# A change to a kernel

A Trainium2 kernel in raw Bass. Each change is traced through the code before it is run; then its result is given, and at the end why.

## The inputs

From the reference program:

~~~python
D_MODEL = 1024
BATCH = 1
SEQ = 512
DEPTH = 2
SSM_GROUP = 16
N_GROUPS = D_MODEL // SSM_GROUP
SSM_STATE = 64
N_HEADS = 16
HEAD_DIM = D_MODEL // N_HEADS
ATTN_DIM = N_HEADS * HEAD_DIM
D_FF = 4 * D_MODEL
Q_BLOCK = 128
N_A_LAYERS = DEPTH // 2
N_B_LAYERS = DEPTH - N_A_LAYERS
RMS_EPS = 1e-6
DT_MIN = 1e-3
DT_MAX = 1e-1
DEPTH_2 = 1
MEM_LEN = 256
DIFF_HEADS = 8
DIFF_HEAD_DIM = 64
DIFF_V_DIM = 2 * DIFF_HEAD_DIM
DIFF_QK_WIDTH = DIFF_HEADS * 2 * DIFF_HEAD_DIM
DIFF_WIDTH = DIFF_HEADS * DIFF_V_DIM
CONV_WIDTH = D_MODEL
CONV_K = 3
MEM_HEADS = 4
MEM_HEAD_DIM = 256
MEM_WIDTH = MEM_HEADS * MEM_HEAD_DIM
N_BRANCH = 3
D_FF_2 = 4 * D_MODEL
NORM_EPS = 1e-6
MASK_VALUE = -1e30
SPLIT_SIZES = (DIFF_QK_WIDTH, DIFF_QK_WIDTH, DIFF_WIDTH, 3 * CONV_WIDTH, MEM_WIDTH, N_BRANCH * D_MODEL)
SPLIT_POINTS = tuple(int(v) for v in np.cumsum(SPLIT_SIZES)[:-1])
PROJ_WIDTH = int(sum(SPLIT_SIZES))
_drawn_inputs = setup_inputs
def setup_inputs(seed=0):
    out = dict(first_inputs(seed))
    for name, value in second_inputs(seed + 1).items():
        if name != "x":
            out[name + "_2"] = value
    return out
def setup_inputs(seed=0):
    import zlib
    import numpy as np
    out = dict(_drawn_inputs(seed))
    spreads = {}
    factors = {'ssm_a_re': 64.0,
     'norm_mem_g_2': 8.0,
     'q_norm_g_2': 6.577,
     'k_norm_g_2': 6.163,
     'lam_k1_2': 2.997,
     'lam_q2_2': 24.141,
     'lam_k2_2': 64.0,
     'subln_g_2': 11.855,
     'mq_norm_g_2': 8.0,
     'mk_norm_g_2': 8.0,
     'norm_mlp_g_2': 3.802}
    for name, (base, spread) in spreads.items():
        noise = np.random.default_rng([zlib.crc32(name.encode()), seed]).standard_normal(out[name].shape)
        drawn = base * np.exp(spread * noise) if base else spread * noise
        out[name] = __import__('jax').numpy.asarray(drawn.astype(out[name].dtype))
    for name, factor in factors.items():
        out[name] = (out[name] * factor).astype(out[name].dtype)
    return out
~~~

## The kernel

This version passes the check below. Parts that the changes do not touch are left out, as marked.

~~~python
import math
from contextlib import ExitStack
import numpy as np
import concourse.bass as bass
from concourse import mybir
F32 = mybir.dt.float32
F32R = mybir.dt.float32r
ACT = mybir.ActivationFunctionType
ALU = mybir.AluOpType
AX = mybir.AxisListType
P = 128
D = 1024
L = 512
KC = D // P
TB = L // P
# ... lines 16 to 35 left out
STAGES = [("glu", 16)]
# ... lines 37 to 44 left out
FIRST, COUNT, NSLAB = {}, dict(STAGES), 0
for _n, _c in STAGES:
    FIRST[_n] = NSLAB
    NSLAB += _c
RAW = 4
MEM_SLABS, MEM_PAIRS, MEM_ROWS = 16, 8, 4
VECS = ["mlp0", "mix1", "kv", "mlp1", "final", "mix_2", "memg", "mlp_2", "cw0", "cw1", "cw2", "bg0", "bg1", "bg2"]
COLS = ["bf", "qg", "kg", "sub", "mq0", "mq1", "mk0", "mk1", "sgn"]
# ... lines 53 to 55 left out
class Slab:
    def __init__(self, at, idx, it, body):
        self.at, self.idx, self.it, self.body = at, idx, it, body
    def done(self, d=0):
        n = self.at + d + 1
        return n if self.it is None else self.it * self.body + n
    def raw_full(self, d=0):
        n = 16 * ((self.at + d) // RAW + 1)
        return n if self.it is None else self.it * (16 * self.body // RAW) + n
# ... lines 65 to 70 stand in the diff
    def up(self, sem, by=1):
        self.n[sem] = self.n.get(sem, 0) + by
        return self.now(sem)
    def now(self, sem, d=0):
        n = self.n.get(sem, 0) + d
        return n if self.it is None or not self.per.get(sem) else self.it * self.per[sem] + n
def loop(eng, cnt, times, per):
    before = {s: cnt.n.get(s, 0) for s in per}
    with eng.Fori(0, times) as it:
        cnt.it, cnt.per = it, per
        yield it
        cnt.it, cnt.per = None, {}
# ... lines 83 to 85 left out
def slabs(eng, cnt, name, per, body=4, peel=0):
    first, count = FIRST[name], COUNT[name]
# ... lines 88 to 99 left out
def two_blocks(nc, a):
    ctx = ExitStack()
    base = 16512
    KB = 1024
    def at(name, off, shape, dt=F32):
        return nc.alloc_sbuf_tensor_at(name, [P] + list(shape), dt, offset=base + off)
# ... lines 106 to 111 left out
    XH, XL = at("x_hi", P1 * KB, [KC, L], F32R), at("x_lo", (P1 + 16) * KB, [KC, L], F32R)
    AH, AL = at("a_hi", P2 * KB, [KC, L], F32R), at("a_lo", (P2 + 16) * KB, [KC, L], F32R)
    QH, QL = at("q_hi", P3 * KB, [KC, L], F32R), at("q_lo", (P3 + 16) * KB, [KC, L], F32R)
    KH, KL = at("k_hi", P4 * KB, [KC, L], F32R), at("k_lo", (P4 + 16) * KB, [KC, L], F32R)
    VH2, VL2 = at("v2_hi", P2 * KB, [TB, D], F32R), at("v2_lo", (P2 + 16) * KB, [TB, D], F32R)
    NE = TB * (TB + 1) // 2 * P
# ... lines 118 to 127 left out
    D_E = [at(f"dif_e{i}", (48 + 5 * i) * KB, [NE]) for i in range(2)]
# ... lines 129 to 145 left out
    S = ss("ssm_s", G * NK * 4, [G, NK])
# ... lines 147 to 181 left out
    RB = sm("rms", [L])
    T, T2, SQ, ACC, PSQ = (sm(n, [L]) for n in ("t", "t2", "sq", "acc", "psq"))
    VAL = at("val", (P2 + 28) * KB, [L])
    ident = sm("ident", [P])
    onesr, bo64 = sm("ones", [P], F32R), sm("ones64", [P], F32R)
# ... lines 187 to 193 stand in the diff
    vec = {n: VECT[:, i, :] for i, n in enumerate(VECS)}
    col = {n: COLT[:, i:i + 1] for i, n in enumerate(COLS)}
    lamv = at("lam_v", (P4 + 31) * KB, [4 * HD])
    mx, sums, rs = sm("mx", [2, TB]), sm("sums", [2, TB]), sm("rs", [2, TB])
    lam2, nlam, epsc = sm("lam2", [2]), sm("nlam", [1]), sm("epsc", [len(PERS) + 1])
    vec["final_mix"] = sm("final_mix", [KC])[:]
    MBUF = (T, VAL, at("val2", (P2 + 24) * KB, [L]), at("val3", (P2 + 30) * KB, [L]))
# ... lines 201 to 213 left out
    with ctx:
        LIN = [pb("lin0"), pb("lin1")]
# ... lines 216 to 219 left out
        TRP = ctx.enter_context(nc.psum_tensor("tr", [P, 2 * 512], F32))
        TR = [TRP[:, 0:512], TRP[:, 512:1024], pb("tr2")]
        AUX = TR[2]
# ... lines 223 to 237 left out
        s_used, s_evac = sem("slab_used"), sem("slab_evac")
        s_x, s_hid = sem("x_ready"), sem("hid_ready")
        s_t, s_h = sem("t_ready"), sem("h_ready")
# ... lines 241 to 243 left out
        s_ss, s_ms, s_v, s_rt = sem("sumsq_ready"), sem("meansq_ready"), sem("var_ready"), sem("root_ready")
        s_sig, s_sq, s_tp = sem("sig_ready"), sem("square_ready"), sem("transposed")
        s_const = sem("consts_ready")
        s_sqh = sem("square_hi")
# ... lines 248 to 251 left out
        s_ph, s_pl, s_o, s_oh = sem("probs_hi"), sem("probs_lo"), sem("attn_out"), sem("attn_hi")
# ... lines 253 to 279 left out
        def _(sp):
# ... lines 281 to 320 left out
            def z_load(h):
                sp.wait_ge(s_zd[h], 16 * CH)
                sp.dma_start(ZB[:, h * KC // ZP:(h + 1) * KC // ZP, :],
                             a["z"][h * D // ZP:(h + 1) * D // ZP].rearrange("(n p) t -> p n t", p=P)).then_inc(s_zb[h], 16)
# ... lines 325 to 340 left out
            def forget_rows(pair, par):
# ... lines 342 to 347 left out
                for r, (dst, src) in enumerate(((FQB, FPH), (FQB, FPL), (FKB, FNH), (FKB, FNL))):
                    sp.dma_start(dst[f + r:f + r + 1, par, :].bitcast(F32), src[h:h + 1, :].bitcast(F32)).then_inc(s_frow[par], 16)
            qkv0 = FIRST["fox_qkv"]
            first, last = (qkv0 + 6) // RAW * RAW, -(-(qkv0 + 30) // RAW) * RAW
# ... lines 352 to 367 left out
        def _(pe):
            c = Counts()
            def linear(sl, xh, xl, cols=L, mid=None, ready=None, mid_at=3):
                b = (sl.at) % 2
                pe.wait_ge(s_lo, sl.done())
                if sl.at >= 2:
                    pe.wait_ge(s_evac, sl.done(-2))
                out = LIN[b][:, 0:cols]
# ... lines 376 to 382 stand in the diff
                    nc.tensor.matmul(out, WH[:, b, w], xl[:, k, 0:cols], start=False, stop=False)
                    last = nc.tensor.matmul(out, WL[:, b, w], xh[:, k, 0:cols], start=False, stop=(k == KC - 1))
                last.then_inc(s_used, 1)
            def mean_square(cols=L, wait=True):
                pe.wait_ge(s_ss, c.up(s_ss))
                nc.tensor.matmul(AUX[:, 0:cols], onesd, ACC[:, 0:cols], start=True, stop=True).then_inc(s_ms, 1)
            def chunks(n=KC, per=1):
                x0 = c.now(s_x)
                c.up(s_x, n)
                return lambda k: x0 + per * (k + 1)
            def stage(name, xh, xl, cols=L, ready=None, norm=False, mid=None, mid_at=3):
                first = ready is not None
                second = None
                for sl in slabs(pe, c, name, {}, peel=int(first)):
# ... lines 397 to 401 left out
                    first = False
            mem_at = [0]
            def memory(n):
                for i in range(mem_at[0], mem_at[0] + n):
                    slab, k = divmod(i, KC)
                    pair, half = divmod(slab, 2)
                    bank = MB_OF[pair]
                    if k == 0:
                        pe.wait_ge(s_mw[slab % RAW], 16 * (slab // RAW + 1))
# ... lines 411 to 468 left out
            def within(b):
                pe.wait_ge(s_mt[b % 2], 16 * CH * (b // 2 + 1))
                if WB[b] in MB_OF:
                    pe.wait_ge(s_mread, max(p for p in range(MEM_PAIRS - 1) if MB_OF[p] is WB[b]) + 1)
# ... lines 473 to 505 left out
            def glu_part(sl, chunks_of):
# ... lines 507 to 513 left out
                if chunks_of[-1] == KC - 1:
                    last.then_inc(s_used, 1)
# ... lines 516 to 523 left out
            def mlp(name):
                ready = chunks()
                hid0 = c.now(s_hid)
                buf = [(AH, AL), (QH, QL)]
                for part in ("up0", "up1", "down0", "up2", "down1", "up3", "down2", "down3"):
                    q = int(part[-1])
                    if part[:-1] == "up":
                        stage(f"{name}.{part}", XH, XL, L, ready, True)
                        ready = None
# ... lines 533 to 537 left out
            def to_keys(name, xh, xl, cols=L, blocks=TB, first=None, behind=None):
                def turn(t, x_seen):
                    pe.wait_ge(s_x, x_seen)
                    for b in range(blocks):
                        last = nc.tensor.transpose(TR[0][:, b * P:(b + 1) * P], t[:, b * P:(b + 1) * P], ident[:])
                    last.then_inc(s_tp, 1)
                before = None
                for sl in slabs(pe, c, name, {s_x: 4}, peel=1):
# ... lines 546 to 552 stand in the diff
                    c.up(s_x)
                def last_turn():
                    pe.wait_ge(s_evac, FIRST[name] + COUNT[name])
                    turn(T2, c.now(s_x, -1))
                return last_turn
            stage("fox_f", AH, AL, L, chunks(2 * KC, 2))
# ... lines 559 to 580 left out
            def causal_values(out, vh, vl, ph, pl, cols):
                for kb in range(TB):
# ... lines 583 to 585 left out
                    dst = out[:, kb * P:L]
# ... lines 587 to 619 left out
            def fox_o_part(sl, chunks_of):
# ... lines 621 to 630 left out
                if chunks_of[-1] == KC - 1:
                    last.then_inc(s_used, 1)
# ... lines 633 to 669 left out
            for i in range(2, COUNT["fox_o"]):
                linear(Slab(FIRST["fox_o"] + i, i, None, 0), QH, QL)
            mlp("mlp2")
            def final_mean_squares():
                pe.wait_ge(s_xcomb, 1)
                nc.tensor.matmul(AUX[:], onesd, SQ[:], start=True, stop=True).then_inc(s_ms, 1)
                nc.tensor.matmul(TR[1][:], onesd, ACC[:], start=True, stop=True).then_inc(s_ms, 1)
            def square_sums(out, ones, hi, start=True, stop=True):
# ... lines 678 to 697 stand in the diff
                    for i, qb in enumerate(bank):
                        n, q = (qb + 1) * P, slice(qb * P, (qb + 1) * P)
                        nc.tensor.matmul(CS[qb], QH[rows, h, q], KH[rows, h, 0:n], start=(i == 0), stop=False)
                        nc.tensor.matmul(CS[qb], QH[rows, h, q], KL[rows, h, 0:n], start=False, stop=False)
                        nc.tensor.matmul(CS[qb], QL[rows, h, q], KH[rows, h, 0:n], start=False, stop=False)
# ... lines 703 to 705 left out
                    last.then_inc(s_sc, 1)
            dif_x0 = c.now(s_x)
            def first_scores():
                pe.wait_ge(s_x, dif_x0 + 2 * KC + 1)
                dif_scores(0, 0)
# ... lines 711 to 718 stand in the diff
                square_sums(AUX, onesr, HSQH)
            for h in range(DH):
                linear(Slab(FIRST["conv"] + 3 * h, 3 * h, None, 0), XH, XL, mid=head_mean_square if h else tail, mid_at=2 if h else 3)
                linear(Slab(FIRST["conv"] + 3 * h + 1, 3 * h + 1, None, 0), XH, XL)
                if h == 0:
                    pe.wait_ge(s_x, c.now(s_x))
                causal_transposes(D_E[0])
# ... lines 726 to 766 left out
            def mem_scores(h):
                for qb in range(TB):
                    q = slice(qb * P, (qb + 1) * P)
                    for j in range(2):
                        ch = 2 * h + j
                        nc.tensor.matmul(MS[qb], KH[:, ch, q], MKH[:, ch, :], start=(j == 0), stop=False)
                        nc.tensor.matmul(MS[qb], KH[:, ch, q], MKL[:, ch, :], start=False, stop=False)
                        last = nc.tensor.matmul(MS[qb], KL[:, ch, q], MKH[:, ch, :], start=False, stop=(j == 1))
# ... lines 775 to 787 stand in the diff
                if h + 1 < MH:
                    pe.wait_ge(s_x, mem_x0 + 2 * (h + 2))
                    mem_scores(h + 1)
                for qb in range(TB):
                    pe.wait_ge(s_p, c.up(s_p))
                    for kb in range(MB):
                        last = nc.tensor.transpose(TR[kb][:, qb * P:(qb + 1) * P], M_E[:, qb, kb * P:(kb + 1) * P], ident[:])
# ... lines 795 to 812 left out
        def _(act):
            c = Counts()
            def split_hi(sl):
                if sl.at + 2 >= NSLAB: return
                b, r = (sl.at + 2) % 2, (sl.at + 2) % RAW
                act.wait_ge(s_raw[r], sl.raw_full(2))
                if sl.at >= 0:
                    act.wait_ge(s_used, sl.done())
                nc.scalar.activation(WH[:, b, :], raw[:, r, :], ACT.Copy).then_inc(s_hi, 1)
            def f32(ap):
                return ap.bitcast(F32)
            def hi(dst, src, scale=1.0):
                nc.scalar.activation(dst, src, ACT.Copy, scale=scale).then_inc(s_h, 1)
            def root(y, ms, per=D, ready=s_ms):
                act.wait_ge(ready, c.up(ready))
                i = PERS.index(per) if per else len(PERS)
                nc.scalar.activation(y, ms, ACT.Abs_reciprocal_sqrt, bias=epsc[:, i:i + 1]).then_inc(s_rt, 1)
                c.up(s_rt)
            def root_and_half_square(y, ms, t, per):
                root(y, ms, per)
                act.wait_ge(s_rt, c.now(s_rt))
                nc.scalar.activation(t, y, ACT.Square, scale=0.5 ** 0.5).then_inc(s_rt, 1)
                c.up(s_rt)
            act.dma_start(T2[:, 0:5 * G], a["ssm_s"]).then_inc(s_in[0], 16)
# ... lines 837 to 840 left out
            for dst, name in ((Cre, "c_re"), (Cim, "c_im")):
                act.dma_start(dst[:], a[name]).then_inc(s_in[4], 16)
# ... lines 843 to 846 left out
            for h in range(2):
                g = slice(h * G // 2, (h + 1) * G // 2)
                nc.scalar.activation(USQ[:, g, :], U[:, g, :], ACT.Square).then_inc(s_usq, 1)
            def mem_read(p):
# ... lines 851 to 855 left out
                nc.scalar.activation(mem_stage[p], MB_OF[p][:], ACT.Copy).then_inc(s_mread, 1)
            top, bot = slice(0, NS), slice(NS, P)
            act.wait_ge(s_pow, 1)
            for first, x, y in ((0, XT, YT), (1, XTP, YTP)):
                if first:
                    act.wait_ge(s_in[2], 16)
                    act.wait_ge(s_me, 16)
                    for k in range(KC):
                        nc.scalar.activation(ME[:, k, :], ME[:, k, :], ACT.Copy, scale=vec["memg"][:, k:k + 1]).then_inc(s_mex, 1)
                j = slice(first, first + CH)
                nc.scalar.activation(x[top], LR[top, j, :], ACT.Copy).then_inc(s_xt, 1)
                nc.scalar.activation(x[bot], LI[bot, j, :], ACT.Copy).then_inc(s_xt, 1)
                nc.scalar.activation(y[top], LI[top, j, :], ACT.Copy, scale=-1.0).then_inc(s_xt, 1)
# ... lines 869 to 941 left out
            def mlp(name, next_gain, squares=False):
                buf = (AH, QH)
# ... lines 944 to 962 left out
            def keys(name, dst, blocks=TB, behind=None):
                for sl in slabs(act, c, name, {s_tp: 4}, peel=int(behind is not None)):
                    split_hi(sl)
                    if behind is not None and sl.idx == 0:
                        behind()
                    act.wait_ge(s_tp, c.up(s_tp))
                    hi(dst[:, 0:blocks, bass.ds(sl.chunk() * P, P)], TR[0][:, 0:blocks * P].rearrange("p (b d) -> p b d", b=blocks))
# ... lines 970 to 975 left out
            def fox_q_hi(j):
                act.wait_ge(s_evac, fox_slab(j).done())
                for par in range(2):
                    hi(FQB[HALF[par], par, :], T[HALF[par], :])
                    nc.scalar.activation(FQA[HALF[par], par, :], T[HALF[par], :], ACT.Copy).then_inc(s_dup, 1)
            def fox_k_hi(j):
                act.wait_ge(s_evac, fox_slab(j).done())
                for par in range(2):
                    hi(FKA[HALF[par], par, :], T[HALF[par], :])
                    nc.scalar.activation(FKA[HALF[1 - par], par, :], T[HALF[par], :], ACT.Copy).then_inc(s_dup, 1)
# ... lines 986 to 993 left out
            def causal_exps(E, comp=0):
                for bank in BANKS:
                    act.wait_ge(s_mx, c.up(s_mx))
                    for qb in bank:
                        nc.scalar.activation(E[:, E_OFF[qb]:E_OFF[qb] + (qb + 1) * P], CS[qb], ACT.Exp, bias=mx[:, comp, qb:qb + 1],
                                             accum_out=sums[:, comp, qb:qb + 1]).then_inc(s_e, 1)
            def causal_hi(dst):
                act.wait_ge(s_tp, c.up(s_tp))
                for bank, n in ((0, L), (1, L), (2, 2 * P)):
                    nc.scalar.activation(dst[:, bank * L:bank * L + n], TR[bank][:, 0:n], ACT.Copy).then_inc(s_ph, 1)
            FOLD = (SQ, PSQ)
            def fox_fold(par):
                act.wait_ge(s_o, c.up(s_o))
                nc.scalar.activation(FOLD[par][0:HD, :], TR[0][HD:P, :], ACT.Copy).then_inc(s_fold, 1)
            def fox_out(par, ch):
                act.wait_ge(s_sum, 2 * ch + par + 1)
                nc.scalar.activation(QH[HALF[par], ch, :], ACC[HALF[par], :], ACT.Copy).then_inc(s_oh, 1)
# ... lines 1011 to 1040 left out
            def residual_hi(name, g):
                for sl in slabs(act, c, name, {}):
                    split_hi(sl)
                    act.wait_ge(s_evac, sl.done())
                    hi(row(XH, sl.chunk()), row(R, sl.chunk()), gain(g, sl.chunk()))
            act.wait_ge(s_v, c.up(s_v))
            nc.scalar.activation(lam2[:], lam2[:], ACT.Exp).then_inc(s_rt, 1)
            c.up(s_rt)
            residual_hi("fox_o", "mlp1")
            act.wait_ge(s_gfm, 1)
            mlp("mlp2", (("final_mix", XH),), True)
# ... lines 1052 to 1082 stand in the diff
            for h in range(DH):
                conv = [Slab(FIRST["conv"] + 3 * h + i, 3 * h + i, None, 0) for i in range(3)]
                if h:
                    causal_exps(D_E[1], 1)
                    root_and_half_square(ACC[:], AUX[:], T2[:], 2 * HD)
                    dif_out(h - 1)
                split_hi(conv[0])
                split_hi(conv[1])
                causal_hi(D_PH)
                if h + 1 < DH:
                    causal_exps(D_E[0], 0)
                split_hi(conv[2])
                act.wait_ge(s_t, c.up(s_t))
                hi(KH[:, h, :], CY[:, h, :])
                act.wait_ge(s_o, c.up(s_o))
                nc.scalar.activation(HSQH[:], TR[0][:], ACT.Square).then_inc(s_sqh, 1)
                nc.scalar.activation(SQ[:], TR[0][:], ACT.Square).then_inc(s_sqh, 1)
                nc.scalar.activation(T[:], TR[0][:], ACT.Copy).then_inc(s_oh, 1)
            root_and_half_square(ACC[:], AUX[:], T2[:], 2 * HD)
            dif_out(DH - 1)
            def memory_in(i):
                if i == 0:
                    act.wait_ge(s_evac, FIRST["conv"] + COUNT["conv"])
                    act.wait_ge(s_o, c.now(s_o))
                    act.wait_ge(s_mst, 16 * MEM_PAIRS)
                    act.dma_start(MX[:], a["mem"]).then_inc(s_memin, 16)
                    for h in range(MH):
# ... lines 1110 to 1114 left out
            def mixed(name, b):
                for sl in slabs(act, c, name, {s_mg: 2}, peel=1):
                    split_hi(sl)
                    if sl.idx % 2 == 0:
                        act.wait_ge(s_evac, sl.done())
                        nc.scalar.activation(SQ[:], T[:], ACT.Sigmoid, bias=gain(b, sl.chunk(2))).then_inc(s_sig, 1)
# ... lines 1121 to 1130 left out
            def conv_out():
                act.wait_ge(s_krt, 1)
                for sl in slabs(act, c, "conv_o", {s_mg: 2, s_kt: 1, s_km: 1, s_kn: 1}):
                    split_hi(sl)
                    h = sl.chunk(4)
                    if sl.idx % 2 == 0:
                        act.wait_ge(s_evac, sl.done())
                        nc.scalar.activation(SQ[:], T[:], ACT.Sigmoid, bias=gain("bg1", sl.chunk(2))).then_inc(s_sig, 1)
                    else:
                        c.up(s_mg)
                    if sl.idx % 4 == 0:
                        act.wait_ge(s_kt, c.up(s_kt))
                        nc.scalar.activation(KSQ[:], heads(KR, h), ACT.Square).then_inc(s_ksq, 1)
                    if sl.idx % 4 == 1:
                        for mb in range(MB):
                            v = bass.ds(h * 2 * P, 2 * P) if not isinstance(h, int) else slice(2 * h * P, 2 * (h + 1) * P)
                            nc.scalar.activation(MVH[:, mb, v], VR[:, mb, v], ACT.Copy, scale=KEYR[:, mb:mb + 1]).then_inc(s_vhi, 1)
                    if sl.idx % 4 == 2:
                        act.wait_ge(s_km, c.up(s_km))
                        nc.scalar.activation(KACC[:], AUX[:, 0:ML], ACT.Abs_reciprocal_sqrt, bias=epsc[:, 1:2]).then_inc(s_kroot, 1)
                    if sl.idx % 4 == 3:
                        act.wait_ge(s_kn, c.up(s_kn))
                        nc.scalar.activation(heads(MKH, h), heads(KR, h), ACT.Copy).then_inc(s_khi, 1)
            conv_out()
            def mem_exps():
                for qb in range(TB):
                    if qb % 2 == 0:
# ... lines 1158 to 1164 stand in the diff
                for kb in range(MB):
                    nc.scalar.activation(M_PH[:, kb, :], TR[kb][:], ACT.Copy).then_inc(s_ph, 1)
                if h + 1 < MH:
                    mem_exps()
                split_hi(Slab(FIRST["mem_g"] + 2 * h + 1, 2 * h + 1, None, 0))
                for j in range(2):
                    act.wait_ge(s_o, c.up(s_o))
                    nc.scalar.activation(KH[:, 2 * h + j, :], MO[j][:], ACT.Copy).then_inc(s_oh, 1)
            act.wait_ge(s_evac, FIRST["mem_g"] + COUNT["mem_g"])
# ... lines 1174 to 1182 left out
        def _(dve):
            c = Counts()
            TT, STT, TS = nc.vector.tensor_tensor, nc.vector.scalar_tensor_tensor, nc.vector.tensor_scalar
# ... lines 1186 to 1190 left out
            def split_lo(sl):
                if sl.at + 2 >= NSLAB: return
                b, r = (sl.at + 2) % 2, (sl.at + 2) % RAW
                dve.wait_ge(s_hi, sl.done(2))
                TT(WL[:, b, :], raw[:, r, :], f32(WH[:, b, :]), ALU.subtract).then_inc(s_lo, 1)
            def lo(dst, src, h, ready, scale=1.0):
                dve.wait_ge(s_h, c.up(s_h))
                STT(out=dst, in0=src, scalar=scale, in1=f32(h), op0=ALU.mult, op1=ALU.subtract).then_inc(ready, 1)
                c.up(ready)
# ... lines 1200 to 1204 left out
            def split_read():
                dve.wait_ge(s_x, c.now(s_x))
# ... lines 1207 to 1213 left out
            def minus_inv_rms(y, ms, cols, per):
                t = T2[:, 0:cols]
                dve.wait_ge(s_rt, c.up(s_rt, 2))
                after(STT(out=t, in0=ms, scalar=EPS * per / D, in1=t, op0=ALU.add, op1=ALU.mult))
                after(STT(out=y, in0=t, scalar=-1.5, in1=y, op0=ALU.add, op1=ALU.mult))
# ... lines 1219 to 1363 left out
            def mlp(name, next_gain):
                hid = ((AH, AL), (QH, QL))
                for part in ("up0", "up1", "down0", "up2", "down1", "up3", "down2", "down3"):
# ... lines 1367 to 1369 left out
                    for sl in slabs(dve, c, f"{name}.{part}", {s_t: 4, s_h: 4, s_hid: 4} if up else {s_h: 4 * len(next_gain), s_x: 4 * len(next_gain)} if last else {}, peel=int(part == "up0")):
                        dve.wait_ge(s_used, sl.done())
                        n = sl.chunk()
                        if up:
                            first = part == "up0" and sl.idx == 0
# ... lines 1375 to 1395 left out
            def keys(name, rb, h, l, cols=L, blocks=TB, behind=None):
                for sl in slabs(dve, c, name, {s_h: 4, s_x: 4}, peel=int(behind is not None)):
                    dve.wait_ge(s_used, sl.done())
                    TT((T, T2)[sl.idx % 2][:, 0:cols], LIN[sl.at % 2][:, 0:cols], rb, ALU.mult).then_inc(s_evac, 1)
                    split_lo(sl)
                    if behind is not None and sl.idx == 0:
                        behind()
                    s = bass.ds(sl.chunk() * P, P)
                    lo(l[:, 0:blocks, s], TR[0][:, 0:cols].rearrange("p (b d) -> p b d", b=blocks), h[:, 0:blocks, s], s_x)
# ... lines 1405 to 1453 left out
            def causal_max(comp=0):
# ... lines 1455 to 1471 left out
            def fox_sum(par):
                dve.wait_ge(s_fold, c.up(s_fold))
                dve.wait_ge(s_x, c.now(s_x))
                TT(ACC[HALF[par], :], TR[0][0:HD, :], FOLD[par][0:HD, :], ALU.add).then_inc(s_sum, 1)
            def fox_out(par, ch):
                dve.wait_ge(s_oh, c.up(s_oh))
                TT(QL[HALF[par], ch, :], ACC[HALF[par], :], f32(QH[HALF[par], ch, :]), ALU.subtract).then_inc(s_x, 1)
# ... lines 1479 to 1511 left out
            def residual(name, g):
                for sl in slabs(dve, c, name, {s_h: 4, s_x: 4}):
                    n = sl.chunk()
                    dve.wait_ge(s_used, sl.done())
                    TT(row(R, n), row(R, n), LIN[sl.at % 2][:], ALU.add).then_inc(s_evac, 1)
# ... lines 1517 to 1538 left out
            dve.wait_ge(s_gfm, 1)
            mlp("mlp2", (("final_mix", XH, XL),))
            dve.wait_ge(s_xsum, 1)
            STT(out=SQ[:], in0=ACC[:], scalar=EPS, in1=PSQ[:], op0=ALU.mult, op1=ALU.add).then_inc(s_xcomb, 1)
            split_lo(Slab(FIRST["dif_q"], 0, None, 0))
            inv_root(RB[:], AUX[:], T2[:], EPS * EPS)
# ... lines 1545 to 1579 stand in the diff
                refine(PSQ[:], TR[1][:], ACC[:], EPS)
            keys("dif_v", RB[:], VH2, VL2, behind=behind_first_values)
            def dif_probs():
                dve.wait_ge(s_e, c.up(s_e, 2 * TB))
                after(nc.vector.reciprocal(rs[:], sums[:]))
                after(TS(rs[:, 1, :], rs[:, 1, :], nlam[:], None, ALU.mult))
# ... lines 1586 to 1590 left out
            def dif_norm():
                minus_inv_rms(ACC[:], AUX[:], L, 2 * HD)
                dve.wait_ge(s_oh, c.up(s_oh))
                STT(out=T[:], in0=T[:], scalar=col["sub"], in1=ACC[:], op0=ALU.mult, op1=ALU.mult).then_inc(s_t, 1)
# ... lines 1595 to 1597 left out
            for h in range(DH):
# ... lines 1599 to 1604 left out
                dve.wait_ge(s_used, conv[0].done())
                TT(u, LIN[conv[0].at % 2][:], RB[:], ALU.mult).then_inc(s_evac, 1)
# ... lines 1607 to 1609 left out
                dve.wait_ge(s_used, conv[1].done())
                dve.wait_ge(s_evac, conv[0].done())
                TT(u, LIN[conv[1].at % 2][:], u, ALU.mult).then_inc(s_evac, 1)
# ... lines 1613 to 1621 left out
                dve.wait_ge(s_used, conv[2].done())
                TT(y, LIN[conv[2].at % 2][:], y, ALU.mult).then_inc(s_evac, 1)
                split_lo(conv[2])
                dve.wait_ge(s_evac, conv[2].done())
                TT(y, y, RB[:], ALU.mult).then_inc(s_t, 1)
# ... lines 1627 to 1630 left out
            def mixed(name, first=False):
                per = {s_sig: 2, s_mg: 2}
                for sl in slabs(dve, c, name, per):
                    dve.wait_ge(s_used, sl.done())
                    if sl.idx % 2 == 0:
                        split_read()
                        TT(T[:], LIN[sl.at % 2][:], RB[:], ALU.mult).then_inc(s_evac, 1)
# ... lines 1638 to 1641 left out
                    if first:
                        TT(row(M, n), LIN[sl.at % 2][:], SQ[:], ALU.mult).then_inc(s_evac, 1)
# ... lines 1644 to 1647 left out
                    TT(T2[:], LIN[sl.at % 2][:], SQ[:], ALU.mult).then_inc(s_evac, 1)
                    split_lo(sl)
                    dve.wait_ge(s_evac, sl.done())
                    TT(row(M, n), row(M, n), T2[:], ALU.add).then_inc(s_mg, 1)
# ... lines 1652 to 1660 left out
            def conv_out():
                for sl in slabs(dve, c, "conv_o", {s_sig: 2, s_mg: 2, s_kroot: 1, s_khi: 1, s_vhi: 2, s_step: 3}):
                    dve.wait_ge(s_used, sl.done())
                    h, n = sl.chunk(4), sl.chunk(2)
                    if sl.idx % 2 == 0:
                        split_read()
                        TT(T[:], LIN[sl.at % 2][:], RB[:], ALU.mult).then_inc(s_evac, 1)
                    else:
                        dve.wait_ge(s_sig, c.up(s_sig))
                        TT(T2[:], LIN[sl.at % 2][:], SQ[:], ALU.mult).then_inc(s_evac, 1)
                    split_lo(sl)
                    if sl.idx % 2:
                        dve.wait_ge(s_evac, sl.done())
                        TT(row(M, n), row(M, n), T2[:], ALU.add).then_inc(s_mg, 1)
# ... lines 1675 to 1677 left out
                    if sl.idx % 4 == 1:
                        for mb in range(MB):
                            v = bass.ds(h * 2 * P, 2 * P) if not isinstance(h, int) else slice(2 * h * P, 2 * (h + 1) * P)
                            dve.wait_ge(s_vhi, c.up(s_vhi))
                            STT(out=MVL[:, mb, v], in0=VR[:, mb, v], scalar=KEYR[:, mb:mb + 1], in1=f32(MVH[:, mb, v]),
                                op0=ALU.mult, op1=ALU.subtract).then_inc(s_mkv, 1)
# ... lines 1684 to 1692 left out
                    if sl.idx % 4 == 3:
                        dve.wait_ge(s_khi, c.up(s_khi))
                        TT(heads(MKL, h), heads(KR, h), f32(heads(MKH, h)), ALU.subtract).then_inc(s_mkv, 2)
            conv_out()
            def mem_max():
# ... lines 1698 to 1703 left out
            def mem_gate(i):
                sl = Slab(FIRST["mem_g"] + i, i, None, 0)
                dve.wait_ge(s_used, sl.done())
                TT(MG[i][:], LIN[sl.at % 2][:], RB[:], ALU.mult).then_inc(s_evac, 1)
                split_lo(sl)
            def mem_probs():
                dve.wait_ge(s_e, c.up(s_e, TB))
# ... lines 1711 to 1717 stand in the diff
                mem_gate(2 * h)
                if h + 1 < MH:
                    mem_max()
                for kb in range(MB):
                    dve.wait_ge(s_ph, c.up(s_ph))
                    i = TT(M_PL[:, kb, :], TR[kb][:], f32(M_PH[:, kb, :]), ALU.subtract)
                i.then_inc(s_pl, 1)
                mem_gate(2 * h + 1)
                for j in range(2):
                    dve.wait_ge(s_oh, c.up(s_oh))
                    TT(KL[:, 2 * h + j, :], MO[j][:], f32(KH[:, 2 * h + j, :]), ALU.subtract).then_inc(s_x, 1)
                    c.up(s_x)
            for n in range(KC):
                sl = Slab(FIRST["mem_o"] + n, n, None, 0)
                dve.wait_ge(s_used, sl.done())
# ... lines 1733 to 1735 left out
                TT(T2[:], LIN[sl.at % 2][:], MG[n][:], ALU.mult).then_inc(s_evac, 1)
                split_lo(sl)
                dve.wait_ge(s_evac, sl.done())
                TT(M[:, n, :], M[:, n, :], T2[:], ALU.add).then_inc(s_mg, 1)
# ... lines 1740 to 1746 left out
        def _(pool):
            c = Counts()
            g_ = nc.gpsimd
# ... lines 1750 to 1783 left out
            def lag_zero(b):
                pool.wait_ge(s_kp, 2 * (b + 1))
                lag0 = KP[0:GC, b % 2, :, CH - 1, :]
                g_.tensor_tensor(lag0, lag0, DK[0:GC, b * GB:(b + 1) * GB, :], ALU.add).then_inc(s_kd, 1)
# ... lines 1788 to 1790 left out
            for b in range(BATCHES):
# ... lines 1792 to 1802 left out
                g_.tensor_tensor(clb, clb, TC[:], ALU.add).then_inc(s_cl, 1)
# ... lines 1804 to 1811 left out
            for n in range(KC):
                pool.wait_ge(s_t, c.up(s_t))
                square_sum(R[:, n, :], n)
            pool.sem_inc(s_ss, 1)
            def residual_squares(stage):
                for n in range(KC):
                    pool.wait_ge(s_evac, FIRST[stage] + n + 1)
# ... lines 1819 to 1827 left out
            residual_squares("fox_o")
            for n in range(1, KC):
                pool.wait_ge(s_xq, 2 * (n + 1))
                for total, squares in ((PSQ, XQG), (ACC, XQ)):
                    after(g_.tensor_tensor(total[:], squares[:, 0, :] if n == 1 else total[:], squares[:, n, :], ALU.add))
# ... lines 1833 to 1840 stand in the diff
            pool.wait_ge(s_memin, 16)
            for n in range(KC):
                square_sum(MX[:, n, :], n, ML, MSQ)
            pool.sem_inc(s_ss, 1)
            for n in range(COUNT["mem_q"]):
                square_lo(SQH)
            residual_squares("merge_o")
TWO_PI = (6.28125, float(np.float32(0.0019350051879882812)), float(np.float32(2 * math.pi - 6.28125 - 0.0019350051879882812)))
def kernel(**inputs):
# ... lines 1850 to 1858 left out
        up, down = cols(w1), [cols(w2[q * D:(q + 1) * D]) for q in range(QUARTERS)]
# ... lines 1860 to 1883 left out
    def col(v):
# ... lines 1885 to 1919 left out
~~~

## The check

Each version is built for the chip and then run in the instruction-level simulator with its race detector on. The run must end, and the outputs must be finite and agree with the reference within bounds. A version can fail by a data race, a semaphore race, a deadlock, NaN or inf, wrong values, a read of memory that it has not written, or a refusal by the build. The simulator fills memory that was never written with NaN and refuses most reads of bytes that still belong to an earlier tile.

## Change 1, to the kernel above

~~~diff
--- before.py
+++ after.py
@@ -65,6 +65,9 @@
     def chunk(self, per=1):
         n = self.idx // per
         return n if self.it is None else self.it * (self.body // per) + n
+QK = 16
+def mean_at(i):
+    return max(KC * (i + 1) + KC - 1, 2 * KC + KC - 1 + 7 * i)
 class Counts:
     def __init__(self):
         self.n, self.it, self.per = {}, None, {}
@@ -187,7 +190,7 @@
     onesd = onesr[:].bitcast(F32)
     ones_build = RB[:, P:3 * P].rearrange("p (i n) -> p i n", i=2)
     bo16 = PSQ[:, 0:P]
-    SQL = at("sq_lo", 198 * KB, [L], F32R)[:]
+    SQL = at("sq_lo", 198 * KB, [L], F32R)
     SQH, HSQH = at("sq_hi", (P2 + 4) * KB, [L], F32R), at("head_sq_hi", 58 * KB, [L], F32R)
     maskr, identr = sm("mask_r", [P], F32R), sm("ident_r", [P], F32R)
     VECT, COLT = sm("vecs", [len(VECS), KC]), sm("cols", [len(COLS)])
@@ -376,7 +379,10 @@
                 for k in range(KC):
                     if ready is not None:
                         pe.wait_ge(s_x, ready(k))
-                    if k == mid_at and mid is not None:
+                    if isinstance(mid, dict):
+                        if k in mid:
+                            mid[k]()
+                    elif k == mid_at and mid is not None:
                         mid()
                     w = slice(k * P, (k + 1) * P)
                     nc.tensor.matmul(out, WH[:, b, w], xh[:, k, 0:cols], start=(k == 0), stop=False)
@@ -546,7 +552,7 @@
                     def mid():
                         pe.wait_ge(s_evac, sl.done(-1))
                         turn((T, T2)[(sl.idx + 1) % 2], c.now(s_x, -1))
-                    linear(sl, xh, xl, cols, mid if before else first, mid_at=3 if before else 5)
+                    linear(sl, xh, xl, cols, mid if before else first)
                     if behind is not None and before is None:
                         behind()
                     before = sl
@@ -678,20 +684,26 @@
                 pe.wait_ge(s_sqh, c.up(s_sqh, 2))
                 nc.tensor.matmul(out[:], ones[:], hi[:], start=start, stop=False)
                 pe.wait_ge(s_sq, c.up(s_sq))
-                nc.tensor.matmul(out[:], ones[:], SQL, start=False, stop=stop).then_inc(s_ms, 1)
-            def head_norm(name, ones, xh, xl, group=1, ready=None, first=None, before_last=None):
-                def means(i):
-                    out = AUX if i != 1 or ready is None else TR[0]
-                    square_sums(out, ones, SQH, i % group == 0, i % group == group - 1)
-                for i in range(COUNT[name]):
-                    late = i == 1 and ready is not None
-                    mid = first if i == 0 else final_mean_squares if late else (lambda: means(i - 1))
-                    if before_last is not None and i == COUNT[name] - 1:
+                nc.tensor.matmul(out[:], ones[:], SQL[:], start=False, stop=stop).then_inc(s_ms, 1)
+            def qk_mean(i):
+                return lambda: square_sums((AUX, TR[0])[i % 2], bo64, SQH)
+            def query_keys(ready, before_last):
+                for n in range(QK):
+                    mids = {mean_at(i) % KC: qk_mean(i) for i in range(QK) if mean_at(i) // KC == n}
+                    if n == 1:
+                        mids[3] = final_mean_squares
+                    if n == QK - 1:
                         before_last()
-                    linear(Slab(FIRST[name] + i, i, None, 0), xh, xl, mid=mid, ready=None if i else ready, mid_at=3 if late else 5)
-                    if late:
-                        means(0)
-                return lambda: means(COUNT[name] - 1)
+                    linear(Slab(FIRST["dif_q"] + n, n, None, 0), XH, XL, mid=mids, ready=None if n else ready)
+                return {mean_at(QK - 1) % KC: qk_mean(QK - 1)}
+            def mem_queries(before_last):
+                def mean(i):
+                    return {KC - 1: lambda: square_sums((AUX, TR[0])[i // 2 % 2], onesr, SQH, i % 2 == 0, i % 2 == 1)}
+                for n in range(KC):
+                    if n == KC - 1:
+                        before_last()
+                    linear(Slab(FIRST["mem_q"] + n, n, None, 0), XH, XL, mid=mean(n - 1) if n else None)
+                return mean(KC - 1)
             def dif_scores(h, comp):
                 rows = slice(HD * comp, HD * comp + HD)
                 for bank in BANKS:
@@ -711,8 +723,7 @@
             def second_scores():
                 pe.wait_ge(s_e, c.up(s_e, TB))
                 dif_scores(0, 1)
-            tail = head_norm("dif_q", bo64, XH, XL, ready=chunks())
-            tail = head_norm("dif_k", bo64, XH, XL, first=tail, before_last=first_scores)
+            tail = query_keys(chunks(), first_scores)
             c.up(s_x, 2 * KC)
             tail = to_keys("dif_v", XH, XL, first=tail, behind=second_scores)
             def head_mean_square():
@@ -775,13 +786,13 @@
                     if qb % 2:
                         last.then_inc(s_sc, 1)
             def mem_gate(i, mid=None):
-                linear(Slab(FIRST["mem_g"] + i, i, None, 0), XH, XL, mid=mid, mid_at=5)
+                linear(Slab(FIRST["mem_g"] + i, i, None, 0), XH, XL, mid=mid)
             mem_x0 = c.now(s_x)
             def first_mem_scores():
                 pe.wait_ge(s_x, mem_x0 + 2)
                 pe.wait_ge(s_mkv, 4 * MH)
                 mem_scores(0)
-            tail = head_norm("mem_q", onesr, XH, XL, 2, before_last=first_mem_scores)
+            tail = mem_queries(first_mem_scores)
             for h in range(MH):
                 mem_gate(2 * h, tail if h == 0 else None)
                 pe.wait_ge(s_e, c.up(s_e, TB))
@@ -1052,31 +1063,53 @@
             split_hi(Slab(FIRST["dif_q"], 0, None, 0))
             root(RB[:], AUX[:], None)
             root(PSQ[:], TR[1][:])
-            def head_norm(name, dst, bufs, cols=L, group=1, per=D, before_last=None, pair_first=False):
-                def his(first):
-                    for i in range(first, first + group):
+            def squares(src):
+                nc.scalar.activation(SQH[:], src[:], ACT.Square).then_inc(s_sqh, 1)
+                nc.scalar.activation(SQ[:], src[:], ACT.Square).then_inc(s_sqh, 1)
+            def qk_root(i):
+                root_and_half_square(ACC[:], (AUX, TR[0])[i % 2][:], T2[:], D)
+            def qk_hi(i):
+                act.wait_ge(s_t, c.up(s_t))
+                hi((QH if i < KC else KH)[:, i % KC, :], MBUF[i % 4][:])
+            def query_keys(before_last):
+                for n in range(1, QK):
+                    if n == QK - 1:
+                        before_last()
+                    means = [i for i in range(QK) if mean_at(i) // KC == n]
+                    for i in means:
+                        qk_root(i)
+                        if i == means[-1]:
+                            split_hi(Slab(FIRST["dif_q"] + n, n, None, 0))
+                        act.wait_ge(s_evac, FIRST["dif_q"] + i + 2)
+                        squares(MBUF[(i + 1) % 4])
+                        qk_hi(i)
+                    if n == 1:
+                        split_hi(Slab(FIRST["dif_q"] + n, n, None, 0))
+                        act.wait_ge(s_evac, FIRST["dif_q"] + 1)
+                        squares(MBUF[0])
+                qk_root(QK - 1)
+                qk_hi(QK - 1)
+            query_keys(lambda: causal_exps(D_E[0], 0))
+            keys("dif_v", VH2, behind=lambda: causal_exps(D_E[1], 1))
+            def mem_queries(before_last):
+                def group_his(g):
+                    for i in range(2 * g, 2 * g + 2):
                         act.wait_ge(s_t, c.up(s_t))
-                        hi(dst[:, i, :], bufs[i % len(bufs)][:, 0:cols])
-                for i in range(COUNT[name]):
-                    sl = Slab(FIRST[name] + i, i, None, 0)
-                    if before_last is not None and i == COUNT[name] - 1:
+                        hi(KH[:, i, :], MBUF[i % 4][:])
+                for n in range(KC):
+                    if n == KC - 1:
                         before_last()
-                    act.wait_ge(s_evac, sl.done())
-                    nc.scalar.activation(SQH[:], bufs[i % len(bufs)][:], ACT.Square).then_inc(s_sqh, 1)
-                    nc.scalar.activation(SQ[:], bufs[i % len(bufs)][:], ACT.Square).then_inc(s_sqh, 1)
-                    if i and i % group == 0:
-                        his(i - group)
-                    if sl.at != FIRST["dif_q"]:
-                        split_hi(sl)
-                    if i % group == group - 1:
-                        ms = TR[0] if pair_first and i == 1 else AUX
-                        root_and_half_square(ACC[:, 0:cols], ms[:, 0:cols], T2[:, 0:cols], per)
-                    else:
+                    if n % 2:
                         act.wait_ge(s_ms, c.up(s_ms))
-                his(COUNT[name] - group)
-            head_norm("dif_q", QH, (T, VAL), pair_first=True)
-            head_norm("dif_k", KH, (T, VAL), before_last=lambda: causal_exps(D_E[0], 0))
-            keys("dif_v", VH2, behind=lambda: causal_exps(D_E[1], 1))
+                    elif n:
+                        root_and_half_square(ACC[:], (AUX, TR[0])[(n // 2 - 1) % 2][:], T2[:], 2 * P)
+                    split_hi(Slab(FIRST["mem_q"] + n, n, None, 0))
+                    act.wait_ge(s_evac, FIRST["mem_q"] + n + 1)
+                    squares(MBUF[n % 4])
+                    if n and n % 2 == 0:
+                        group_his(n // 2 - 1)
+                root_and_half_square(ACC[:], TR[0][:], T2[:], 2 * P)
+                group_his(KC // 2 - 1)
             def dif_out(n):
                 act.wait_ge(s_t, c.up(s_t))
                 hi(QH[:, n, :], T[:])
@@ -1158,7 +1191,7 @@
                         act.wait_ge(s_mx, c.up(s_mx))
                     nc.scalar.activation(M_E[:, qb, :], MS[qb], ACT.Exp,
                                          bias=mx[:, 0, qb:qb + 1], accum_out=sums[:, 0, qb:qb + 1]).then_inc(s_e, 1)
-            head_norm("mem_q", KH, MBUF, L, 2, 2 * P, mem_exps)
+            mem_queries(mem_exps)
             for h in range(MH):
                 split_hi(Slab(FIRST["mem_g"] + 2 * h, 2 * h, None, 0))
                 act.wait_ge(s_tp, c.up(s_tp))
@@ -1545,35 +1578,40 @@
             resid_root = c.up(s_rt)
             def norm_resid(n):
                 STT(out=R[:, n, :], in0=R[:, n, :], scalar=gain("final", n), in1=PSQ[:], op0=ALU.mult, op1=ALU.mult).then_inc(s_rnorm, 1)
-            def head_norm(name, rb, gs, h, l, bufs, cols=L, group=1, per=D, before_last=None, in_last=None, pair_first=False):
-                def los(first):
-                    for i in range(first, first + group):
-                        lo(l[:, i, :], bufs[i % len(bufs)][:, 0:cols], h[:, i, :], s_x)
-                for i in range(COUNT[name]):
-                    sl = Slab(FIRST[name] + i, i, None, 0)
-                    if before_last is not None and i == COUNT[name] - 1:
+            def query_evac(slab, buf):
+                dve.wait_ge(s_used, slab + 1)
+                split_read()
+                TT(buf[:], LIN[slab % 2][:], RB[:], ALU.mult).then_inc(s_evac, 1)
+            def query_norm(ms, bufs, gains, per, slab):
+                minus_inv_rms(ACC[:], ms[:], L, per)
+                dve.wait_ge(s_evac, slab + 1)
+                for b, g in zip(bufs, gains):
+                    STT(out=b[:], in0=b[:], scalar=col[g], in1=ACC[:], op0=ALU.mult, op1=ALU.mult).then_inc(s_t, 1)
+                    c.up(s_t)
+            def query_keys(before_last):
+                first = FIRST["dif_q"]
+                def qk_norm(i):
+                    query_norm((AUX, TR[0])[i % 2], [MBUF[i % 4]], ["qg" if i < KC else "kg"], D, first + i)
+                def qk_lo(i):
+                    h, l = (QH, QL) if i < KC else (KH, KL)
+                    lo(l[:, i % KC, :], MBUF[i % 4][:], h[:, i % KC, :], s_x)
+                for n in range(1, QK):
+                    if n == QK - 1:
                         before_last()
-                    for n in range(2 * i if pair_first and i < 2 else i, 2 if pair_first and i == 0 else i + 1):
-                        dve.wait_ge(s_used, FIRST[name] + n + 1)
-                        split_read()
-                        TT(bufs[n % len(bufs)][:, 0:cols], LIN[(FIRST[name] + n) % 2][:, 0:cols], rb, ALU.mult).then_inc(s_evac, 1)
-                    if i and i % group == 0:
-                        los(i - group)
-                    if sl.at != FIRST["dif_q"]:
-                        split_lo(sl)
-                    if i % group < group - 1:
-                        continue
-                    if in_last is not None and i == COUNT[name] - 1:
-                        in_last()
-                    minus_inv_rms(ACC[:, 0:cols], (TR[0] if pair_first and i == 1 else AUX)[:, 0:cols], cols, per)
-                    dve.wait_ge(s_evac, sl.done())
-                    for j in range(group):
-                        s = bufs[(i - group + 1 + j) % len(bufs)][:, 0:cols]
-                        STT(out=s, in0=s, scalar=col[gs[j]], in1=ACC[:, 0:cols], op0=ALU.mult, op1=ALU.mult).then_inc(s_t, 1)
-                        c.up(s_t)
-                los(COUNT[name] - group)
-            head_norm("dif_q", RB[:], ["qg"], QH, QL, (T, VAL), pair_first=True)
-            head_norm("dif_k", RB[:], ["kg"], KH, KL, (T, VAL), before_last=causal_max)
+                    if n == 1:
+                        query_evac(first, MBUF[0])
+                    query_evac(first + n, MBUF[n % 4])
+                    means = [i for i in range(QK) if mean_at(i) // KC == n]
+                    for i in means:
+                        qk_norm(i)
+                        if i == means[0]:
+                            split_lo(Slab(first + n, n, None, 0))
+                        qk_lo(i)
+                    if n == 1:
+                        split_lo(Slab(first + n, n, None, 0))
+                qk_norm(QK - 1)
+                qk_lo(QK - 1)
+            query_keys(causal_max)
             def behind_first_values():
                 causal_max(1)
                 dve.wait_ge(s_rt, resid_root)
@@ -1711,7 +1749,26 @@
                 after(nc.vector.reciprocal(rs[:, 0, :], sums[:, 0, :]))
                 for qb in range(TB):
                     TS(M_E[:, qb, :], M_E[:, qb, :], rs[:, 0, qb:qb + 1], None, ALU.mult).then_inc(s_p, 1)
-            head_norm("mem_q", RB[:], ["mq0", "mq1"], KH, KL, MBUF, L, 2, 2 * P, mem_max, mem_probs)
+            def mem_queries(before_last, after_last):
+                first = FIRST["mem_q"]
+                def group_norm(g):
+                    query_norm((AUX, TR[0])[g % 2], [MBUF[2 * g % 4], MBUF[2 * g % 4 + 1]], ["mq0", "mq1"], 2 * P, first + 2 * g + 1)
+                def group_los(g):
+                    for i in range(2 * g, 2 * g + 2):
+                        lo(KL[:, i, :], MBUF[i % 4][:], KH[:, i, :], s_x)
+                for n in range(KC):
+                    if n == KC - 1:
+                        before_last()
+                    query_evac(first + n, MBUF[n % 4])
+                    if n and n % 2 == 0:
+                        group_norm(n // 2 - 1)
+                    split_lo(Slab(first + n, n, None, 0))
+                    if n and n % 2 == 0:
+                        group_los(n // 2 - 1)
+                after_last()
+                group_norm(KC // 2 - 1)
+                group_los(KC // 2 - 1)
+            mem_queries(mem_max, mem_probs)
             for h in range(MH):
                 if h:
                     mem_probs()
@@ -1833,8 +1890,8 @@
             pool.sem_inc(s_xsum, 1)
             def square_lo(hi):
                 pool.wait_ge(s_sqh, c.up(s_sqh, 2))
-                g_.tensor_tensor(SQL, SQ[:], hi[:].bitcast(F32), ALU.subtract).then_inc(s_sq, 1)
-            for n in range(COUNT["dif_q"] + COUNT["dif_k"]):
+                g_.tensor_tensor(SQL[:], SQ[:], hi[:].bitcast(F32), ALU.subtract).then_inc(s_sq, 1)
+            for n in range(QK):
                 square_lo(SQH)
             for h in range(DH):
                 square_lo(HSQH)
~~~

### Trace

1. Hunks in order.
 - `QK = 16` and `mean_at` are new.
 - `SQL` becomes a handle, and its two printed uses become `SQL[:]`.
 - `linear` accepts a dict of mids keyed by k.
 - `to_keys` drops `mid_at=5` for its first slab.
 - PE `head_norm` becomes `query_keys` (dif_q and dif_k as 16 slabs, means alternating `(AUX, TR[0])`) and `mem_queries` (means per group g in `(AUX, TR[0])[g % 2]`). `mem_gate` drops `mid_at`.
 - ACT `head_norm` becomes `squares`, `qk_root`, `qk_hi`, `query_keys` and `mem_queries`, with four buffers MBUF.
 - DVE `head_norm` becomes `query_evac`, `query_norm`, `query_keys` and `mem_queries(mem_max, mem_probs)`.
 - Pool counts `QK` squares.

2. `mean_at(i) = max(8i+15, 23+7i)`. i=0 gives 23 (slab 2, k=7); i=1 gives 30 (slab 3, k=6); i=6 gives 65 (slab 8, k=1); i=7 gives 72 (slab 9, k=0); i=8 gives 79 (slab 9, k=7); i=9 gives 87 (slab 10, k=7); i=14 gives 127 (slab 15, k=7); i=15 gives 135 (slab 16, k=7). Slab 9 has distinct keys 0 and 7. Slab 1 has only key 3, `final_mean_squares`. i=15 goes to dif_v's first slab as a dict. `qk_mean(i)` binds i by argument, so there is no late binding.

3. First trips: can they deadlock? ACT n=1 does `split_hi` of slab 1, waits for evac of slab 0 and runs `squares(MBUF[0])`. DVE n=1 evacuates slabs 0 and 1, then `split_lo`. PE slab 2 needs slab 0's evac and slab 0's earlier `split_lo`; its mean 0 at k=7 needs squares(0). ACT n=2 runs `qk_root(0)`, `split_hi`, squares(1), then `qk_hi(0)`, which waits for `s_t`. DVE n=2 runs evac 2, `qk_norm(0)`, `split_lo`, `qk_lo(0)`. Each wait has an earlier producer, so this closes.

4. Slab 9, with two means: DVE calls `split_lo` at `means[0]`, ACT calls `split_hi` at `means[-1]`. Is that a cycle? PE at k=7 needs squares(8), which ACT issues after `qk_root(7)` and evac of slab 8, without needing evac 9. Slab 9 then ends, DVE evacuates it and norms 7. ACT's `qk_hi(7)` gets its `s_t`, `qk_root(8)` already has mean 8, and `split_hi` of slab 9 feeds DVE's waiting `split_lo`. `qk_lo(7)` and `qk_norm(8)` follow. No cycle.

5. Banks and buffers in `query_keys`. Mean i+2 writes the bank that norm i read. Squares(i+2) follow `qk_hi(i)`'s wait on `s_t` on ACT, and `square_sums` waits for `s_sqh`, so the read comes first. ACC and T2 are rewritten by `qk_root(i+1)` after the same wait. SQH, SQ and SQL are rewritten after `s_ms` of the preceding mean. Evac n overwrites `MBUF[n % 4]`, last read by `qk_lo(n-4)`; `split_read` waits for `s_x` up to that count. TR[1], which the later `refine` needs, is not touched.

6. Last trip into dif_v: mean 15 is in TR[0], and `turn` also writes TR[0], at slab 1 of dif_v. `turn` comes after `pe.wait_ge(s_evac, sl.done(-1))`, the evac of dif_v slab 0, which DVE issues after `qk_norm(15)` and `qk_lo(15)`; `lo` waits on `s_h`, which ACT raises after the `s_t` of that norm. The TR[0] read is therefore finished. VH2 and VL2 overlap SQH and val2/val/val3, but ACT enters `keys` after `qk_hi(15)` and DVE after `qk_lo(15)`. `first_scores` waits for `dif_x0 + 2 * KC + 1`: 8 chunks, 8 query los, 1 key lo. That count agrees.

7. `mem_queries` counts. PE mean i runs in slab i+1 at k=7, mean 7 in mem_g slab 0. ACT waits `s_ms` at n=1,3,5,7 and roots at n=2,4,6 and at the end: 8 waits for 8 means. Groups 0 to 3 go to AUX, TR[0], AUX, TR[0]. Norm g reads the matching `[g % 2]`. Between a group's two matmul pairs no other group starts in its bank. MBUF[0] is rewritten at n=4, after `group_los(0)` at n=2. These close.

8. The tail: group 3 lives in TR[0]. What else writes TR[0] next? PE, for h=0, runs `mem_gate(0, tail)` with mean 7 at k=7, then `pe.wait_ge(s_e, c.up(s_e, TB))`, then `pe.wait_ge(s_x, mem_x0 + 2 * (h + 2))`, that is mem_x0+4, `mem_scores(1)`, then per qb `pe.wait_ge(s_p, c.up(s_p))` and `nc.tensor.transpose(TR[kb][:, qb * P:(qb + 1) * P], ...)` with kb starting at 0. So the transposes overwrite TR[0].

9. Which of those waits follows the reads of TR[0]? The readers are ACT's final `root_and_half_square(ACC[:], TR[0][:], ...)` and DVE's `group_norm(KC // 2 - 1)`.
 - `s_e` comes from `mem_exps`, which ACT issues at n=7, ahead of the final root.
 - `s_x` at mem_x0+4 is met by `group_los(0)` and `group_los(1)`, the second at n=4.
 - `s_p` comes from `mem_probs`, which is `after_last()`, issued on DVE before `group_norm(3)`. It needs only `s_e`, so all four increments can arrive before mean 7 exists.
 - `mem_gate(0)`'s `s_lo` needs the `split_lo` of mem_q slab 6, also earlier.

10. Could PE's work in between order it? `mem_scores(1)` is 24 matmuls with no wait on ACT's root or on DVE's norm. After them PE transposes into TR[0] freely. DVE's `minus_inv_rms` first waits for two `s_rt` increments, the root and the half square, and only then reads TR[0]. Nothing orders PE's write after either read. In the removed code the last means stood in AUX, bank TR[2], which `TR[kb]` does not reach if MB is 2 (256 memory rows); there the early `in_last()` was harmless. The Trainium skill's PSUM page says that a TensorE write beside a ScalarE or VectorE read in the same bank and quadrant is a collision that the hardware neither arbitrates nor stalls.

11. The remaining places: the `SQL` handle is indexed at every printed use; hidden uses are not visible. The dropped `mid_at=5` moves mids to k=3, and each mid carries its own waits. Pool's 16 trips match squares 0 to 15.

12. Forecast: the dif_q/dif_k pipeline holds. The mem_q tail does not: group 3's mean square sits in TR[0] while `mem_probs` already releases the transposes that overwrite TR[0]. That missing order exists on every schedule, and a race detector should report it; wrong values could be the consequence if it did not. No earlier fault was found.

Verdict before the run: it fails with a data race (chance of passing: 4 in 100).

### Result

The version failed with a data race.

~~~text
PsumBankConflict: PSUM bank conflict (core 0): PE WRITE(tr) and the earlier Activation READ(tr) both use PSUM bank 5, partitions 0-31, and nothing orders them: the earlier instruction is Activation instruction #1040 and engine PE is only synchronized with Activation instructions through #1039.
Prior Instruction I-12457 : ACT Activation wait:S[meansq_ready]>=38 out=[dt.float32@acc_135_set:[[512, 128], [1, 512]]] in=[dt.float32@tr_set:[[1024, 128], [1, 512]], dt.float32@epsc_154_set+1:[[4, 128], [1, 1]], 1, 0] func=ActivationFunctionType.Abs_reciprocal_sqrt  update:S[root_ready]++1
Current Instruction I-7826 :  PE Matmult wait:S[probs_ready]>=97 out=[dt.float32@tr_set:[[1024, 128], [1, 128]]] in=[dt.float32@ident_138_set:[[128, 128], [1, 128]], dt.float32@mem_e_89_set:[[1024, 128], [1, 128]]] start_tensor_calc=True stop_tensor_calc=True is_transpose=True tile_size=(128, 128) tile_position=(0, 0) 
~~~

## Trying a fix

Steps 8 to 10 found it: Activation #1040, waiting `meansq_ready` >= 38, is group 3's root reading `tr`; the PE transpose waiting `probs_ready` >= 97 overwrites that bank 5. The repair must put `s_p` behind both reads, so `after_last()` follows `group_norm(3)`.

~~~diff
--- before.py
+++ after.py
@@ -1766,6 +1766,6 @@
                     if n and n % 2 == 0:
                         group_los(n // 2 - 1)
+                group_norm(KC // 2 - 1)
                 after_last()
-                group_norm(KC // 2 - 1)
                 group_los(KC // 2 - 1)
             mem_queries(mem_max, mem_probs)
~~~

`group_norm(3)` waits for ACT's root and then reads `TR[0]`, so every later `s_p` follows both reads. No cycle arises: mean 7 runs inside `mem_gate(0)`, before PE waits for `s_e` or `s_p`. Counts stay the same, and `mem_probs` still precedes `mem_gate(0)`'s evacuation. The `query_keys` tail is already ordered by step 6. The remaining risk is a later fault, in left-out lines or buffer overlaps, that this stop hid. Chance of passing: 85 in 100.

The patched version passed the check.

The pass confirms that holding `after_last()` behind `group_norm(KC // 2 - 1)` closes the reported pair, and no later fault showed in the check; the patched version was not run on a chip. It is a cure: DVE reads `TR[0]` after the root and raises `s_p` after that. The banks still alternate as the change set out. Given up is the freedom of `mem_probs` to run before the last norm. The word "must" in the try is too strong: by the code, a PE wait ahead of the transposes on a count raised after both reads would also order them.

## Why change 1 failed

The deciding rule is the check's: accesses by two engines to one PSUM bank and quadrant need an order. The Trainium skill's PSUM page agrees. A chip is exposed to a collision or an overwritten mean square (not run).

Before change 1, every `mem_q` mean stood in AUX, which is TR[2]. With two memory blocks `TR[kb]` does not reach that bank, so an early `mem_probs` did no harm.

The trace in hindsight. The forecast was right for the right cause. Steps 8 to 10 decided it. The unordered pair that the run reported is the ACT root's read and PE's transpose; the DVE read in `group_norm(KC // 2 - 1)` was equally unordered by the code, and the patched version orders both.

Step 11 is false in "The dropped `mid_at=5` moves mids to k=3". In the printed calls that lost `mid_at=5` the mids are dicts, so `linear` ignores `mid_at`: dif_v's first slab uses key 135 % 8 = 7 and `mem_gate(0, tail)` uses KC - 1 = 7, as steps 2 and 8 had it.

Step 9's `split_lo` of "mem_q slab 6" assumes that mem_g directly follows mem_q; that stage table is left out.

To carry over. When a change moves or alternates the PSUM banks of a pipelined reduction, check for each group, the last one included, that the next writer of its bank waits, directly or through other waits, for a count raised after every engine's reads of that group are done.
